# A change to a kernel

A Trainium2 kernel in Tile for eight cores. Each change is traced through the code before it is run; then its result is given, and at the end why.

## The inputs

From the reference program:

~~~python
D_MODEL = 1024
BATCH = 1
SEQ = 1024
DEPTH = 1
DEC_BATCH = 1
DEC_SEQ = 256
PAST_LEN = 128
D_MIX = D_MODEL
HEAD_DIM = 64
D_ATTN = D_MIX // 2
N_HEADS = D_ATTN // HEAD_DIM
N_KV_HEADS = 2
Q_PER_KV = N_HEADS // N_KV_HEADS
D_KV = N_KV_HEADS * HEAD_DIM
D_CONV = D_MIX - D_ATTN
CONV_WIDTH = 31
CONV_PAD = CONV_WIDTH // 2
D_IN = D_ATTN + 2 * D_KV + 2 * D_CONV
N_EXPERTS = 16
CAPACITY_FACTOR = 2
D_EXPERT = D_MODEL
GRID_W = 64
ROPE_THETA = 10000.0
ROPE_AXIS_DIM = HEAD_DIM // 2
Q_BLOCK = 128
EPS = 1e-6
kernel_name = "hybrid_conformer_axialgqa_ec_moe_encoder"
_drawn_inputs = setup_float32
def setup_float32(seed: int = 0) -> dict:
    key = jax.random.key(0)
    ks = jax.random.split(key, 24)
    f32 = jnp.float32
    nrm = lambda k, shape, sc: jax.random.normal(k, shape, f32) * sc
    D = D_MODEL
    return {
        "x_prompt": nrm(ks[0], (BATCH, SEQ, D), 1.0),
        "x_sample": nrm(ks[1], (DEC_BATCH, DEC_SEQ, D), 1.0),
        "c_prompt": nrm(ks[2], (BATCH, D), 1.0),
        "c_sample": nrm(ks[3], (DEC_BATCH, D), 1.0),
        "ada_w": nrm(ks[4], (DEPTH, D, 6 * D), 0.5 * D ** -0.5),
        "ada_b": nrm(ks[5], (DEPTH, 6 * D), 0.02),
        "norm_mix": 1.0 + nrm(ks[6], (DEPTH, D), 0.05),
        "w_in": nrm(ks[7], (DEPTH, D, D_IN), D ** -0.5),
        "q_norm": 1.0 + nrm(ks[8], (DEPTH, HEAD_DIM), 0.05),
        "k_norm": 1.0 + nrm(ks[9], (DEPTH, HEAD_DIM), 0.05),
        "conv_w": nrm(ks[10], (DEPTH, CONV_WIDTH, 1, D_CONV), CONV_WIDTH ** -0.5),
        "conv_b": nrm(ks[11], (DEPTH, D_CONV), 0.02),
        "conv_ln_g": 1.0 + nrm(ks[12], (DEPTH, D_CONV), 0.05),
        "conv_ln_b": nrm(ks[13], (DEPTH, D_CONV), 0.02),
        "w_out": nrm(ks[14], (DEPTH, D_MIX, D), D_MIX ** -0.5),
        "norm_ffn": 1.0 + nrm(ks[15], (DEPTH, D), 0.05),
        "w_router": nrm(ks[16], (DEPTH, D, N_EXPERTS), D ** -0.5),
        "w_gate": nrm(ks[17], (DEPTH, N_EXPERTS, D, D_EXPERT), D ** -0.5),
        "w_up": nrm(ks[18], (DEPTH, N_EXPERTS, D, D_EXPERT), D ** -0.5),
        "w_down": nrm(ks[19], (DEPTH, N_EXPERTS, D_EXPERT, D), D_EXPERT ** -0.5),
    }
def setup_float32(seed=0):
    import zlib
    import numpy as np
    out = dict(_drawn_inputs(seed))
    spreads = {}
    factors = {'ada_b': 3.94,
     'norm_mix': 6.786,
     'q_norm': 8.0,
     'k_norm': 8.0,
     'conv_b': 8.0,
     'conv_ln_g': 7.046,
     'conv_ln_b': 8.0,
     'norm_ffn': 5.212}
    for name, (base, spread) in spreads.items():
        noise = np.random.default_rng([zlib.crc32(name.encode()), seed]).standard_normal(out[name].shape)
        drawn = base * np.exp(spread * noise) if base else spread * noise
        out[name] = __import__('jax').numpy.asarray(drawn.astype(out[name].dtype))
    for name, factor in factors.items():
        out[name] = (out[name] * factor).astype(out[name].dtype)
    return out
def setup_inputs():
    return {k: jnp.asarray(v).astype(jnp.bfloat16) for k, v in setup_float32(0).items()}
~~~

## The kernel

This version passes the check below. Parts that the changes do not touch are left out, as marked.

~~~python
import numpy as np
from concourse import mybir
import concourse.bass as bass
C8 = ("core_a", "core_b", "hbm")
BF, F32, F16, F32R, I32 = (mybir.dt.bfloat16, mybir.dt.float32, mybir.dt.float16,
                           mybir.dt.float32r, mybir.dt.int32)
A = mybir.AluOpType
AF = mybir.ActivationFunctionType
X = mybir.AxisListType.X
G8 = [list(range(8))]
def input_shard_spec():
    return {
# ... lines 13 to 21 left out
        "w_down": (None, C8, None, None),
    }
def _rope():
# ... lines 25 to 28 left out
    c = np.repeat(np.cos(ang), 2, axis=1).T
    s = np.repeat(np.sin(ang), 2, axis=1).T
    t = np.zeros((8, 128, 2, 160), np.float32)
    for r in range(8):
        own = np.concatenate([128 * r + np.arange(128), 32 * r + np.arange(32)])
        for i, m in enumerate((c, s)):
            t[r, :, i] = np.concatenate([m[:, own], m[:, own]], 0)
    return t
def kernel(tc, ins, outs):
    nc = tc.nc
    V, S, T, P, SY = nc.vector, nc.scalar, nc.tensor, nc.gpsimd, nc.sync
# ... lines 40 to 56 left out
    def bc(ap, shape):
        return ap.broadcast_to(shape)
    def after(inst, on):
        tc.add_manual_dep(inst.ins, on.ins.name, SYNC, reason="stage the loads")
        return inst
    def exchange(*moves):
        with tc.collective(replica_groups=G8, shared_outs=[m[0] for m in moves], sems=len(moves)) as cc:
            incs = [cc.remote_dma_broadcast_einops(o, i, remote_sem=s_, **{kind: pat})
                    for (o, i, kind, pat), s_ in zip(moves, cc.sems)]
            for (o, i, kind, pat), s_, n in zip(moves, cc.sems, incs):
                cc.wait_inc(s_, n, acquire=[o])
    A2A, AG = ("rearrange", "R p S f -> S p R f"), ("repeat", "R p f -> S p R f")
    with tc.sbuf_pool(name="wts", bufs=1) as wp, tc.sbuf_pool(name="per", bufs=1) as pp, \
            tc.tile_pool(name="dr", bufs=1, space=bass.MemoryType.DRAM) as dp:
        wo = wp.tile([128, 8, 1024], BF, name="wo")
        wg = [wp.tile([128, 8, 1024], BF, name="wg0"), None]
        wu = [wp.tile([128, 8, 1024], BF, name="wu0"), None]
        wd = [None, None]
        xo = pp.tile([128, 1024], BF, name="xo")
        xos = pp.tile([128, 256], BF, name="xos")
        md = pp.tile([128, 32, 2], F32, name="md")
        cst = pp.tile([128, 448], F32, name="cst")
        identf = pp.tile([128, 128], F32, name="identf")
        identh = pp.tile([128, 128], F16, name="identh")
        identb = pp.tile([128, 128], BF, name="identb")
        rcol = pp.tile([128, 74], F32, name="rcol")
        wr = pp.tile([128, 8, 16], BF, name="wr")
        idxb = pp.tile([128, 2], F32, name="idxb")
        tokc = pp.tile([128, 8], F32, name="tokc")
        rows_p = [pp.tile([128, 1024], F16, name=f"rowp{i}") for i in range(4)]
# ... lines 87 to 94 stand in the diff
            return S.activation(dst, tmp, AF.Exp, scale=-0.5)
        def wload(wt, src, c0, c1):
            return [SY.dma_start(out=wt[:, c:c + 2], in_=src.rearrange("(k p) f -> p k f", p=128)[:, c:c + 2])
                    for c in range(c0, c1, 2)]
        with tc.sbuf_pool(name="ph1", bufs=1) as q1:
            with tc.psum_pool(name="ps1", bufs=1) as psp:
                def b1(nm, dt=F32, n=512):
                    return psp.tile([128, n], dt, name=nm, tag="b1", bufs=8)
                S.preload_act_table_set("natural_log_exp_and_others")
# ... lines 104 to 117 stand in the diff
                    for i in range(n):
                        m = T.matmul(pw_[:, 0:w], lhsT=zz[:, 0:128], rhs=zz[:, 0:w], start=True, stop=True)
                        if dep is not None and i == 0:
                            after(m, dep)
                warm(b1("pw0"), 12)
                rc = q1.tile([128, 2], BF, name="rc")
                SY.dma_start(out=rc[:, 0:1], in_=ins["c_prompt"].rearrange("b p -> p b"))
                S.dma_start(out=rc[:, 1:2], in_=ins["c_sample"].rearrange("b p -> p b"))
                ada1 = q1.tile([128, 2048], BF, name="ada1")
                SY.dma_start(out=ada1[:], in_=ins["ada_w"][0][:, 0:2048])
                xs = q1.tile([32, 1024], BF, name="xs")
                SY.dma_start(out=xo[:], in_=ins["x_prompt"][0])
                SY.dma_start(out=xs[:], in_=ins["x_sample"][0])
                rows = q1.tile([74, 128], BF, name="rows")
                for a, n, nm in ((0, 8, "norm_mix"), (8, 8, "norm_ffn"), (16, 48, "ada_b"), (64, 4, "conv_ln_g"), (68, 4, "conv_ln_b")):
                    SY.dma_start(out=rows[a:a + n], in_=ins[nm][0].rearrange("(k p) -> k p", p=128))
                for i, nm in enumerate(("q_norm", "k_norm")):
                    SY.dma_start(out=rows[72 + i:73 + i].rearrange("p (h f) -> p h f", h=2),
                                 in_=bc(ins[nm][0:1, :].unsqueeze(1), [1, 2, 64]))
                SY.dma_start(out=cst[:], in_=const_d[:, :])
                rope = q1.tile([128, 2, 160], F32, name="rope")
                SY.dma_start(out=rope[:], in_=rope_d[bass.ds(pid, 1), :, :, :].rearrange("o p a b -> p (o a) b"))
                wrow = q1.tile([31, 64], BF, name="wrow")
                SY.dma_start(out=wrow[:], in_=ins["conv_w"][0].rearrange("w o c -> w (o c)"))
                cbr = q1.tile([1, 64], BF, name="cbr")
                SY.dma_start(out=cbr[:], in_=ins["conv_b"][0:1, :])
                S.dma_start(out=wr[:], in_=ins["w_router"][0].rearrange("(k p) e -> p k e", p=128))
                S.dma_start(out=idxb[:], in_=idx_d[bass.ds(pid, 1), :, :].rearrange("o p c -> p (o c)"))
                wv = ins["w_in"][0].rearrange("(k p) f -> p k f", p=128)
                wk = q1.tile([128, 8, 256], BF, name="wk")
                wq = q1.tile([128, 8, 512], BF, name="wq")
                wgt = q1.tile([128, 8, 512], BF, name="wgt")
                wvl = q1.tile([128, 8, 512], BF, name="wvl")
# ... lines 151 to 154 left out
                with tc.issue_after(idi.ins):
                    V.tensor_scalar(cl[:], rc[:], -80.0, None, op0=A.max)
                S.activation(cf[:], cl[:], AF.Exp, scale=-1.0)
                S.activation(cf[:], cf[:], AF.Ln, bias=1.0)
                sgi = S.activation(cf[:], cf[:], AF.Exp, scale=-1.0)
                V.tensor_tensor(sc[:], cf[:], rc[:], op=A.mult)
# ... lines 161 to 166 left out
                exchange((mall[:], modp[:], *AG))
                after(SY.dma_start(out=wk[:], in_=wv[:, :, 512:768]), modi)
                for c in range(0, 8, 4):
                    SY.dma_start(out=wq[:, c:c + 4], in_=wv[:, c:c + 4, 0:512])
                for c in range(0, 8, 4):
                    SY.dma_start(out=wgt[:, c:c + 4], in_=wv[:, c:c + 4, 1280:1792])
                for c in range(0, 8, 4):
                    SY.dma_start(out=wvl[:, c:c + 4], in_=wv[:, c:c + 4, 768:1280])
                for c in range(2):
                    SY.dma_start(out=ada2[:, 2048 * c:2048 * c + 2048], in_=ins["ada_w"][0][:, 2048 + 2048 * c:4096 + 2048 * c])
# ... lines 177 to 182 left out
                with tc.issue_after(sgi.ins):
                    S.activation(xn[:], xo[:], AF.Square, accum_out=ssq[:, 0:1])
                    S.activation(xns[:], xs[:], AF.Square, accum_out=ssq[0:32, 1:2])
                rsqrt(rst[:], lnt[:], ssq[:], 1.0 / 1024)
                V.tensor_scalar(xn[:], xo[:], rst[:, 0:1], None, op0=A.mult)
                xni = V.tensor_scalar(xns[:], xs[:], rst[0:32, 1:2], None, op0=A.mult)
                pr_ = b1("prow", BF, 1024)
                T.transpose(pr_[:, 0:74], rows[:], identb[0:74, 0:74])
                with tc.issue_after(xni.ins):
# ... lines 192 to 195 left out
                for k in range(8):
                    T.transpose(pxv(k)[:, 0:128], xn[:, 128 * k:128 * k + 128], identf[:])
                    T.transpose(pxv(k)[:, 128:160], xns[:, 128 * k:128 * k + 128], identf[0:32, 0:32])
                g2m = q1.tile([128, 128], F32R, name="g2m")
                hsr = q1.tile([128, 128], F32R, name="hsr")
                P.tensor_copy(g2m[:], cst[:, 0:128])
                P.tensor_copy(hsr[:], cst[:, 128:256])
                warm(b1("pw1"), 5, modi)
                md1 = q1.tile([128, 16, 2], F32, name="md1")
                gs = q1.tile([128, 8, 2], F32, name="gs")
                V.tensor_reduce(md1[:].rearrange("p a b -> p (a b)"), mall[:].rearrange("p r f -> p f r"), axis=X, op=A.add)
                V.tensor_tensor(md1[:], md1[:], bc(rcol[:, 16:32].unsqueeze(2), [128, 16, 2]), op=A.add)
                V.scalar_tensor_tensor(gs[:], md1[:, 8:16], 1.0, bc(rcol[:, 0:8].unsqueeze(2), [128, 8, 2]), op0=A.add, op1=A.mult)
                h32 = q1.tile([128, 8, 160], F32, name="h32", tag="h32", bufs=1)
                hh = q1.tile([128, 8, 160], F16, name="hh")
                hl = q1.tile([128, 8, 160], F16, name="hl")
                for k in range(8):
                    if k < 5:
                        S.activation(hh[:, k, 0:128], pxv(k)[:, 0:128], AF.Identity, scale=gs[:, k, 0:1], bias=md1[:, k, 0:1])
                    else:
                        V.tensor_scalar(hh[:, k, 0:128], pxv(k)[:, 0:128], gs[:, k, 0:1], md1[:, k, 0:1], op0=A.mult, op1=A.add)
                    V.tensor_scalar(h32[:, k, 128:160], pxv(k)[:, 128:160], gs[:, k, 1:2], md1[:, k, 1:2], op0=A.mult, op1=A.add)
                    if k % 4 == 3:
                        V.tensor_copy(hh[:, k - 3:k + 1, 128:160], h32[:, k - 3:k + 1, 128:160])
                for k in range(8):
                    if k < 5:
                        V.tensor_scalar(h32[:, k, 0:128], pxv(k)[:, 0:128], gs[:, k, 0:1], md1[:, k, 0:1], op0=A.mult, op1=A.add)
                    else:
                        S.activation(h32[:, k, 0:128], pxv(k)[:, 0:128], AF.Identity, scale=gs[:, k, 0:1], bias=md1[:, k, 0:1])
# ... lines 225 to 308 left out
            with tc.psum_pool(name="ps2", bufs=1, reuse_waits="tile") as psp:
# ... lines 310 to 416 left out
                for t in range(10):
                    iv = RVA[:, t, 0, 0:128] if t < 8 else vsm[:, 128 * (t - 8):128 * (t - 8) + 128]
                    T.transpose(pvt[:, 64 * t:64 * t + 64], iv, identh[0:64, 0:64])
                vcp = S.copy(vaug[:, :, 0:64], pvt[:, 0:640].rearrange("p (t f) -> p t f", t=10))
                for s in range(2):
                    (S.copy if s else P.tensor_copy)(A2[64 * s:64 * s + 64, 15 - s:15 - s + 1024].rearrange("p (r f) -> p r f", r=8), RVA[:, :, 1, 0:128])
                for s in range(2):
                    P.tensor_copy(A2[64 * s:64 * s + 64, 1071 - s:1071 - s + 256].rearrange("p (r f) -> p r f", r=8), RVA[:, :, 1, 128:160])
# ... lines 425 to 427 left out
                def stage(wt, src, c0, c1, on):
                    for i_ in wload(wt, src, c0, c1):
                        after(i_, on)
                stage(wo, ins["w_out"][0], 0, 4, vcp)
# ... lines 432 to 434 left out
                p2 = keys_exp(2)
                a0 = values(0, p0)
                stage(wo, ins["w_out"][0], 4, 8, a0)
# ... lines 438 to 440 left out
                a2 = values(2, p2)
                stage(wg[0], ins["w_gate"][0, 0], 0, 4, a2)
                conv([8, 9])
                exchange((Rc[:], mixc[:], *A2A), (Rsc[:], smixc[:], *A2A))
# ... lines 445 to 451 left out
                stage(wg[0], ins["w_gate"][0, 0], 4, 8, a4)
# ... lines 453 to 458 left out
                for i, (n, r_, y_) in enumerate(((128, Rc, yn), (32, Rsc, yns))):
# ... lines 460 to 462 left out
                for i, (n, r_, y_) in enumerate(((128, Rc, yn), (32, Rsc, yns))):
                    yni = V.tensor_scalar(y_[:], r_[:].rearrange("p a b -> p (a b)"), mv[0:n, i, 0:1], rl[0:n, i:i + 1],
                                          op0=A.subtract, op1=A.mult)
                pyv = Mt[:, 0:320].bitcast(F16).rearrange("p (c f) -> p c f", c=4)
                for c in range(4):
                    T.transpose(pyv[:, c, 0:128], yn[:, 128 * c:128 * c + 128], identh[:])
                    T.transpose(pyv[:, c, 128:160], yns[:, 128 * c:128 * c + 128], identh[0:32, 0:32])
                yf = q1.tile([128, 4, 160], F32, name="yf")[:]
                ye_ = q1.tile([128, 8, 160], F32, name="ye_", tag="h32", bufs=1)[:, 0:4]
                for c in range(4):
                    if c % 2:
                        S.activation(yf[:, c], pyv[:, c], AF.Identity, scale=rcol[:, 64 + c:65 + c], bias=rcol[:, 68 + c:69 + c])
                    else:
                        V.tensor_scalar(yf[:, c], pyv[:, c], rcol[:, 64 + c:65 + c], rcol[:, 68 + c:69 + c], op0=A.mult, op1=A.add)
                yci = V.tensor_scalar(ye_, yf, -80.0, None, op0=A.max)
                S.activation(ye_, ye_, AF.Exp, scale=-1.0)
                S.activation(ye_, ye_, AF.Ln, bias=1.0)
                S.activation(ye_, ye_, AF.Exp, scale=-1.0)
                V.tensor_tensor(mixT[:, 4:8], yf, ye_, op=A.mult)
                a6 = values(6, p6, yni)
                stage(wu[0], ins["w_up"][0, 0], 0, 4, a6)
                p8 = keys_exp(8)
                a8 = values(8, p8, yci)
                exchange((Ra[:], mixa[:], *A2A), (Rsa[:], smixa[:], *A2A))
                V.tensor_reduce(md[:].rearrange("p a b -> p (a b)"), mall2[:].rearrange("p r f -> p f r"), axis=X, op=A.add)
                V.tensor_tensor(md[:], md[:], bc(rcol[:, 32:64].unsqueeze(2), [128, 32, 2]), op=A.add)
                g2c = q1.tile([128, 8, 2], F16, name="g2c")
                V.scalar_tensor_tensor(g2c[:], md[:, 16:24], 1.0, bc(rcol[:, 8:16].unsqueeze(2), [128, 8, 2]), op0=A.add, op1=A.mult)
# ... lines 491 to 493 left out
                for i in (0, 1, 2, 3):
                    prw = pS2("prw", F16, 2048)
                    for k in range(8):
                        T.transpose(prw[:, 128 * k:128 * k + 128], bc(vecs[i][:, k, 0:1], [128, 128]), identh[:])
                    (V.tensor_copy if i == 0 else S.copy)(rows_p[i][:], prw[:, 0:1024])
                prs_ = pS2("prs_", F16, 2048)
                for i in range(3):
                    for k in range(8):
                        T.transpose(prs_[32 * (k // 2):32 * (k // 2) + 32, 256 * i + 128 * (k % 2):256 * i + 128 * (k % 2) + 128],
                                    bc(vecs[i][:, k, 1:2], [128, 32]), identh[:], tile_position=(0, 32 * (k // 2)))
                for i in range(3):
                    S.copy(rows_s[i][:], prs_[:, 256 * i:256 * i + 256])
                for g in range(4):
                    P.tensor_copy(xos[32 * g:32 * g + 32], xs[:, 256 * g:256 * g + 256])
                pav = Ot[:, 0:320].bitcast(F16).rearrange("p (c f) -> p c f", c=4)
                for c in range(4):
                    T.transpose(pav[:, c, 0:128], Ra[:].rearrange("p a b -> p (a b)")[:, 128 * c:128 * c + 128], identh[:])
                    T.transpose(pav[:, c, 128:160], Rsa[:].rearrange("p a b -> p (a b)")[:, 128 * c:128 * c + 128], identh[0:32, 0:32])
                wcp = V.tensor_copy(mixT[:, 0:4], pav)
                stage(wu[0], ins["w_up"][0, 0], 4, 8, wcp)
        with tc.sbuf_pool(name="ph2", bufs=1, reuse_waits="tile") as q2, tc.psum_pool(name="ps3", bufs=1, reuse_waits="tile") as psp:
            def ps2(nm):
                return psp.tile([128, 1024], F32, name=nm, tag="b2", bufs=2)
            def ps1(nm, dt=F32, n=512):
                return psp.tile([128, n], dt, name=nm, tag="b1", bufs=4)
            po_ = [ps1(f"po{c}") for c in range(2)]
            for ss in ((4, 5, 6, 7), (0, 1, 2, 3)):
                for c in range(2):
                    for s in ss:
                        T.matmul(po_[c][:], lhsT=mixT[:, s, 0:128], rhs=wo[:, s, 512 * c:512 * c + 512], start=(s == 4), stop=(s == 3))
            pos = ps1("pos")
            for s in (4, 5, 6, 7, 0, 1, 2, 3):
                for g in range(4):
                    T.matmul(pos[32 * g:32 * g + 32, 0:256], lhsT=mixT[:, s, 128:160], rhs=wo[:, s, 256 * g:256 * g + 256],
                             start=(s == 4), stop=(s == 3), tile_position=(0, 32 * g))
# ... lines 529 to 535 stand in the diff
            s2p = q2.tile([128, 1], F32, name="s2p")
            for c in range(2):
                hc = slice(512 * c, 512 * c + 512)
                V.tensor_tensor(x1[:, hc], po_[c][:], rows_p[0][:, hc], op=A.mult)
                V.tensor_tensor(x1[:, hc], x1[:, hc], xo[:, hc], op=A.add)
                S.activation(jk[:, hc], x1[:, hc], AF.Square, accum_out=s2[:, c:c + 1])
            V.tensor_tensor(s2[:, 3:4], s2[:, 0:1], s2[:, 1:2], op=A.add)
            r2 = q2.tile([128, 2], F32, name="r2")
            r2i = rsqrt(r2[:, 0:1], r2[:, 0:1], s2[:, 3:4], 1.0 / 1024)
            h2o = q2.tile([128, 1024], F16, name="h2o")
            h2so = q2.tile([128, 256], F16, name="h2so")
            h2n = q2.tile([32, 1024], F16, name="h2n")
            x1n = q2.tile([32, 8, 128], F16, name="x1n")
            x1h = q2.tile([128, 8, 128], F16, name="x1h")
            hts = q2.tile([128, 256], F32, name="hts")
            V.scalar_tensor_tensor(ht[:, 0:512], x1[:, 0:512], r2[:, 0:1], rows_p[1][:, 0:512], op0=A.mult, op1=A.mult)
            P.tensor_tensor(h2o[:, 0:512], ht[:, 0:512], rows_p[2][:, 0:512], op=A.add)
            V.scalar_tensor_tensor(ht[:, 512:1024], x1[:, 512:1024], r2[:, 0:1], rows_p[1][:, 512:1024], op0=A.mult, op1=A.mult)
            V.tensor_tensor(h2o[:, 512:1024], ht[:, 512:1024], rows_p[2][:, 512:1024], op=A.add)
            V.tensor_tensor(x1s[:], pos[:, 0:256], rows_s[0][:], op=A.mult)
            V.tensor_tensor(x1s[:], x1s[:], xos[:], op=A.add)
            with tc.issue_after(r2i.ins):
                S.activation(hts[:], x1s[:], AF.Square, accum_out=s2p[:])
            pss = ps1("pss")
            T.matmul(pss[:, 0:1], lhsT=cst[:, 256:384], rhs=s2p[:], start=True, stop=True)
            r2s = rsqrt(r2[:, 1:2], r2[:, 1:2], pss[:, 0:1], 1.0 / 1024)
            V.scalar_tensor_tensor(hts[:], x1s[:], r2[:, 1:2], rows_s[1][:], op0=A.mult, op1=A.mult)
            V.tensor_tensor(h2so[:], hts[:], rows_s[2][:], op=A.add)
            for g in range(4):
                V.tensor_copy(h2n[:, 256 * g:256 * g + 256], h2so[32 * g:32 * g + 32])
            with tc.issue_after(r2s.ins):
                S.copy(x1h[:].rearrange("p a b -> p (a b)"), x1)
                for g in range(4):
                    S.copy(x1n[:, 2 * g:2 * g + 2].rearrange("p a b -> p (a b)"), x1s[32 * g:32 * g + 32])
            h2T = q2.tile([128, 8, 128], F16, name="h2T")
            h2Ts = q2.tile([128, 8, 32], F16, name="h2Ts")
            for c in (1, 0):
                ph = ps1("ph", F16, 1024)
                for k in range(4 * c, 4 * c + 4):
                    T.transpose(ph[:, 128 * (k % 4):128 * (k % 4) + 128], h2o[:, 128 * k:128 * k + 128], identh[:])
                (V.tensor_copy if c else S.copy)(h2T[:, 4 * c:4 * c + 4].rearrange("p a b -> p (a b)"), ph[:, 0:512])
            phs = ps1("phs", F16, 1024)
            for k in range(8):
                T.transpose(phs[:, 32 * k:32 * k + 32], h2n[:, 128 * k:128 * k + 128], identh[0:32, 0:32])
            V.tensor_copy(h2Ts[:].rearrange("p a b -> p (a b)"), phs[:, 0:256])
            pl = ps1("pl")
# ... lines 582 to 587 left out
            V.memset(af[:], 0.0)
            mm = q2.tile([128, 2], F32, name="mm")
            sm = q2.tile([128, 2], F32, name="sm")
            kx = q2.tile([128, 8, 4], F32, name="kx")
            V.memset(kx[:], 0.0)
            for i, n in ((0, 128), (1, 32)):
                lv = pl[0:n, 16 * i:16 * i + 16]
                V.tensor_reduce(mm[0:n, i:i + 1], lv, axis=X, op=A.max, negate=True)
                S.activation(af[0:n, i], lv, AF.Exp, bias=mm[0:n, i:i + 1], accum_out=sm[0:n, i:i + 1])
                V.reciprocal(sm[0:n, i:i + 1], sm[0:n, i:i + 1])
                V.tensor_scalar(af[0:n, i], af[0:n, i], sm[0:n, i:i + 1], 1e-30, op0=A.mult, op1=A.max)
                kv_ = kx[0:n, :, 2 * i:2 * i + 2]
                V.tensor_scalar(af[0:n, i].bitcast(I32), af[0:n, i].bitcast(I32), -1024, None, op0=A.bitwise_and)
                V.tensor_tensor(kv_.bitcast(I32), af[0:n, i].bitcast(I32).rearrange("p (a b) -> p a b", b=2),
                                bc(idxb[0:n, i:i + 1].bitcast(I32).unsqueeze(2), [n, 8, 2]), op=A.bitwise_or)
            kr = q2.tile([128, 8, 4], F32, name="kr")
            ks = q2.tile([32, 8, 4], F32, name="ks")
            h2ab = q2.tile([128, 10, 8, 128], BF, name="h2ab", tag="h2a", bufs=1)
            h2a = h2ab[:, 0:8].bitcast(F16).rearrange("p a b c -> p a (b c)")
            sd = dp.tile([8, 32, 1024], F16, name="sd")
# ... lines 608 to 705 stand in the diff
                    V.tensor_copy(gi[:, e, :, 1], tokc[:])
                    V.tensor_copy(gis[:, e, :, 0], kcs[:, :, e])
                    V.tensor_copy(gis[:, e, :, 1], tokc[:, 0:2])
                    pg = ps1("pg")
                    for s in range(8):
                        T.matmul(pg[:, 0:2], lhsT=oh[:, e, s], rhs=gi[:, e, s], start=(s == 0), stop=(s == 7))
                    for h in range(2):
# ... lines 713 to 806 stand in the diff
                for (a, b), s_, i_ in zip(cuts, cc.sems, incs):
                    cc.wait_inc(s_, i_, acquire=[oall[:, a:b]])
            o0 = outs[0].rearrange("b (t p) d -> p (b t) d", p=128)
            o1 = outs[1].rearrange("b (t p) d -> p (b t) d", p=128)
            for t in range(0, 8, 2):
                (SY if t % 4 else S).dma_start(out=o0[:, t:t + 2], in_=oall[:, t:t + 2].rearrange("p t a b -> p t (a b)"))
            SY.dma_start(out=o1, in_=oall[:, 8:10].rearrange("p t a b -> p t (a b)"))
~~~

## The check

Each version is built for the chip and then run in the instruction-level simulator with its race detector on. The run must end, and the outputs must be finite and agree with the reference within bounds. A version can fail by a data race, a semaphore race, a deadlock, NaN or inf, wrong values, a read of memory that it has not written, or a refusal by the build. The simulator fills memory that was never written with NaN and refuses most reads of bytes that still belong to an earlier tile. Tile gives a tile its slot at its first write; tiles of one tag take their slots in the order in which the code first writes them, while other ready work may be reordered; a deadlock over slots is found when the kernel is built.

## Change 1, to the kernel above

~~~diff
--- before.py
+++ after.py
@@ -87,8 +87,8 @@
         rows_s = [pp.tile([128, 256], F16, name=f"rows{i}") for i in range(3)]
         mixT = pp.tile([128, 8, 160], F16, name="mixT")
         iota_s = pp.tile([128, 128], F16, name="iota_s")
+        iota_a = pp.tile([128, 128], F16, name="iota_a")
         iota_t = pp.tile([128, 1024], F16, name="iota_t")
-        onescol = pp.tile([128, 2], F16, name="onescol")
         eps = pp.tile([128, 1], F32, name="eps")
         def rsqrt(dst, tmp, src, scale):
             S.activation(tmp, src, AF.Ln, scale=scale, bias=eps[0:dst.shape[0]])
@@ -104,14 +104,13 @@
                 zz = pp.tile([128, 512], BF, name="zz")
                 V.memset(zz[:], 0.0)
                 V.memset(eps[:], 1e-6)
-                V.memset(onescol[:, 0:1], 1.0)
-                V.memset(onescol[:, 1:2], 0.5)
                 dif = q1.tile([128, 128], F32, name="dif")
                 P.iota(dif[:], pattern=[[1, 128]], base=0, channel_multiplier=-1, allow_small_or_imprecise_dtypes=True)
                 V.tensor_scalar(identf[:], dif[:], 0.0, None, op0=A.is_equal)
                 V.tensor_copy(identb[:], identf[:])
                 idi = V.tensor_copy(identh[:], identf[:])
                 P.iota(iota_s[:], pattern=[[1, 128]], base=0, channel_multiplier=0, allow_small_or_imprecise_dtypes=True)
+                P.iota(iota_a[:], pattern=[[-2, 128]], base=1023, channel_multiplier=0, allow_small_or_imprecise_dtypes=True)
                 P.iota(iota_t[:], pattern=[[1, 1024]], base=0, channel_multiplier=0, allow_small_or_imprecise_dtypes=True)
                 P.iota(tokc[:], pattern=[[128, 8]], base=0, channel_multiplier=1, allow_small_or_imprecise_dtypes=True)
                 def warm(pw_, n, dep=None, w=512):
@@ -529,7 +528,7 @@
             for nm, w_ in (("w_gate", wg), ("w_up", wu)):
                 w_[1] = q2.tile([128, 8, 1024], BF, name=nm + "1")
             stage(wg[1], ins["w_gate"][0, 1], 0, 8, wcp)
-            xh = q2.tile([128, 2, 1024], F32, name="xh", tag="krow", bufs=1)
+            xh = q2.tile([128, 2, 1024], F32, name="xh")
             x1, ht, jk = xh[:, 0], xh[:, 1], xh[:, 1]
             x1s = q2.tile([128, 256], F32, name="x1s")
             s2 = q2.tile([128, 4], F32, name="s2")
@@ -608,98 +607,94 @@
             x1r = q2.tile([128, 8, 128], F16, name="x1r")
             x1rs = q2.tile([32, 8, 128], F16, name="x1rs")
             exchange((kr[:], kx[:], *A2A), (ks[:], kx[0:32], *A2A), (h2a, h2o[:], *AG),
-                     (sd[:], h2n[:], "repeat", "R p f -> S R p f"), (x1r[:], x1h[:], *A2A), (x1rs[:], x1n[:], *A2A))
+                     (sd[:], h2n[:], "repeat", "R p f -> S R p f"))
             kcs = q2.tile([128, 2, 2], F32, name="kcs")
             h2s = q2.tile([128, 2, 1024], F16, name="h2s")
             SY.dma_start(out=h2s[:], in_=sd[:].rearrange("(h s) t d -> (s t) h d", h=2))
-            krs = q2.tile([128, 2, 256], F32, name="krs")
-            krow = q2.tile([128, 2, 1024], F32, name="krow", tag="krow", bufs=1)
+            krs = q2.tile([1, 512], F32, name="krs")
             oh = q2.tile([128, 2, 8, 128], F16, name="oh")
             gi = q2.tile([128, 2, 8, 2], F16, name="gi")
             rk = q2.tile([128, 2, 8], F32, name="rk")
+            V.memset(rk[:], 0.0)
             ohs = q2.tile([128, 2, 2, 32], F16, name="ohs")
             gis = q2.tile([128, 2, 2, 2], F16, name="gis")
             rks = q2.tile([128, 2, 2], F32, name="rks")
-            cms = q2.tile([128, 2, 2, 256], BF, name="cms")
+            V.memset(rks[:], 0.0)
             xe = q2.tile([128, 2, 8, 160], F16, name="xe")
             sl_own = q2.tile([128, 2, 2], F32, name="sl_own")
             sls_own = q2.tile([32, 2, 2], F32, name="sls_own")
-            cm = q2.tile([128, 8, 1024], BF, name="cm", tag="cm", bufs=1)
-            NA = 3
-            def keyrow(e):
-                pk = [ps1("pk") for _ in range(2)]
+            jv = q2.tile([128, 1024], BF, name="jv")
+            ja = q2.tile([128, 1024], BF, name="ja")
+            ON_ACT = (1, 3, 5, 7, 6)
+            order = (0, 1, 2, 3, 5, 4, 7, 6)
+            pk = [ps2(f"pk{e}") for e in range(2)]
+            for e in range(2):
                 for s in range(8):
-                    T.transpose(pk[s // 4][:, 128 * (s % 4):128 * (s % 4) + 128], bc(kr[:, s, e:e + 1], [128, 128]), identf[:])
-                S.copy(krow[:, e, 0:512], pk[0][:])
-                return (V.tensor_copy if e == 0 else S.copy)(krow[:, e, 512:1024], pk[1][:])
-            def compare(e, s):
-                if s < NA:
-                    return S.activation(cm[:, s], krow[:, e], AF.Sign, scale=-1.0, bias=kr[:, s, e:e + 1])
-                return V.tensor_scalar(cm[:, s], krow[:, e], kr[:, s, e:e + 1], None, op0=A.is_lt)
-            order = (3, 0, 4, 5, 1, 6, 2, 7)
-            def count(e):
-                prk = ps1("prk")
-                for n, s in enumerate(order):
-                    for it in range(8):
-                        T.matmul(prk[:, it:it + 1], lhsT=cm[:, s, 128 * it:128 * it + 128],
-                                 rhs=onescol[:, 1:2] if s < NA else onescol[:, 0:1],
-                                 start=(n == 0 and it == 0), stop=(n == 7), skip_group_check=True)
-                V.tensor_scalar(rk[:, e, 0:NA], prk[:, 0:NA], 64.0 * NA - 0.5, None, op0=A.add)
-                V.tensor_scalar(rk[:, e, NA:8], prk[:, NA:8], 64.0 * NA, None, op0=A.add)
-                for s in range(8):
-                    o_ = V.tensor_scalar(oh[:, e, s], iota_s[:], rk[:, e, s:s + 1], None, op0=A.is_equal)
-                return o_
-            def gather(e):
-                for k2 in range(4):
-                    pxe = ps1("pxe")
-                    pv2 = pxe[:, 0:320].rearrange("p (a c) -> p a c", a=2)
-                    for a in range(2):
-                        k = 2 * k2 + a
-                        for s in range(8):
-                            T.matmul(pv2[:, a, 0:128], lhsT=h2a[:, s, 128 * k:128 * k + 128], rhs=oh[:, e, s], start=(s == 0), stop=(s == 7))
-                        for h in range(2):
-                            T.matmul(pv2[:, a, 128:160], lhsT=h2s[:, h, 128 * k:128 * k + 128], rhs=ohs[:, e, h], start=(h == 0), stop=(h == 1))
-                    if k2 % 2:
-                        V.tensor_copy(xe[:, e, 2 * k2:2 * k2 + 2], pv2)
-                    else:
-                        S.copy(xe[:, e, 2 * k2:2 * k2 + 2], pv2)
-            krc = keyrow(0)
+                    krc = T.transpose(pk[e][:, 128 * s:128 * s + 128], bc(kr[:, s, e:e + 1], [128, 128]), identf[:])
             wd[0] = wo
+            wd[1] = q2.tile([128, 8, 1024], BF, name="wd1")
+            stage(wd[0], ins["w_down"][0, 0], 0, 8, krc)
             stage(wu[1], ins["w_up"][0, 1], 0, 8, krc)
-            stage(wd[0], ins["w_down"][0, 0], 0, 8, krc)
-            wp_ = ps1("wp_")
-            warm(wp_, 12, krc)
-            for s in order:
-                compare(0, s)
-            o0 = count(0)
-            keyrow(1)
+            stage(wd[1], ins["w_down"][0, 1], 0, 8, krc)
             pks = ps1("pks")
             for e in range(2):
                 for s in range(8):
                     T.transpose(pks[:, 256 * e + 32 * s:256 * e + 32 * s + 32], bc(ks[:, s, 2 + e:3 + e], [32, 128]), identf[0:32, 0:32])
-            S.copy(krs[:].rearrange("p a b -> p (a b)"), pks[:])
+            def compare(e, s):
+                if s in ON_ACT:
+                    return S.activation(ja[:], pk[e][:], AF.Sign, scale=-1.0, bias=kr[:, s, e:e + 1], accum_out=rk[:, e, s:s + 1])
+                return V.tensor_scalar(jv[:], pk[e][:], kr[:, s, e:e + 1], 0.0, op0=A.is_gt, op1=A.add, accum_out=rk[:, e, s:s + 1])
+            def onehot(e, s):
+                return V.tensor_scalar(oh[:, e, s], (iota_a if s in ON_ACT else iota_s)[:], rk[:, e, s:s + 1], None, op0=A.is_equal)
+            def ranks(e):
+                for s in (1, 3, 5):
+                    compare(e, s)
+                for s in (7, 6):
+                    la = compare(e, s)
+                compare(e, 0)
+                compare(e, 2)
+                onehot(e, 0)
+                onehot(e, 1)
+                onehot(e, 2)
+                compare(e, 4)
+                for s in (3, 5, 4, 7, 6):
+                    lv = onehot(e, s)
+                return la, lv
+            def gather(e):
+                if e == 0:
+                    bk = [ps1("pxe")[:] for _ in range(4)]
+                else:
+                    b2_ = [ps2("pxe2") for _ in range(2)]
+                    bk = [b2_[i // 2][:, 512 * (i % 2):512 * (i % 2) + 512] for i in range(4)]
+                pv2 = [b_[:, 0:320].rearrange("p (a c) -> p a c", a=2) for b_ in bk]
+                for n, s in enumerate(order):
+                    for k in range(8):
+                        T.matmul(pv2[k // 2][:, k % 2, 0:128], lhsT=h2a[:, s, 128 * k:128 * k + 128], rhs=oh[:, e, s],
+                                 start=(n == 0 and k % 2 == 0), stop=(n == 7), skip_group_check=True)
+                for k in range(8):
+                    for h in range(2):
+                        T.matmul(pv2[k // 2][:, k % 2, 128:160], lhsT=h2s[:, h, 128 * k:128 * k + 128], rhs=ohs[:, e, h],
+                                 start=False, stop=(h == 1), skip_group_check=True)
+                r = []
+                for k2 in range(4):
+                    r.append((S.copy if k2 % 2 else V.tensor_copy)(xe[:, e, 2 * k2:2 * k2 + 2], pv2[k2]))
+                return r[3], r[2]
+            la, lv = ranks(0)
+            warm(ps1("wp_"), 5)
+            with tc.issue_after(la.ins):
+                S.copy(krs[:], pks[0:1])
             pkc = ps1("pkc")
             for e in range(2):
                 for h in range(2):
-                    T.transpose(pkc[:, 2 * h + e:2 * h + e + 1], krs[0:1, e, 128 * h:128 * h + 128], identf[0:1, 0:1])
-            V.tensor_copy(kcs[:].rearrange("p a b -> p (a b)"), pkc[:, 0:4])
-            prs = ps1("prs")
+                    T.transpose(pkc[:, 2 * h + e:2 * h + e + 1], krs[0:1, 256 * e + 128 * h:256 * e + 128 * h + 128], identf[0:1, 0:1])
+            with tc.issue_after(lv.ins):
+                V.tensor_copy(kcs[:].rearrange("p a b -> p (a b)"), pkc[:, 0:4])
             for e in range(2):
                 for h in range(2):
-                    with tc.issue_after(o0.ins):
-                        V.tensor_scalar(cms[:, e, h], krs[:, e], kcs[:, h, e:e + 1], None, op0=A.is_lt)
-                for it in range(2):
-                    for h in range(2):
-                        T.matmul(prs[:, 2 * e + it:2 * e + it + 1], lhsT=cms[:, e, h, 128 * it:128 * it + 128],
-                                 rhs=onescol[:, 0:1], start=(h == 0), stop=(h == 1))
-            V.tensor_copy(rks[:].rearrange("p a b -> p (a b)"), prs[:, 0:4])
-            for e in range(2):
-                for h in range(2):
+                    V.tensor_scalar(jv[:, 0:256], pks[:, 256 * e:256 * e + 256], kcs[:, h, e:e + 1], 0.0, op0=A.is_gt, op1=A.add,
+                                    accum_out=rks[:, e, h:h + 1])
                     V.tensor_scalar(ohs[:, e, h], iota_s[:, 0:32], rks[:, e, h:h + 1], None, op0=A.is_equal)
-            gather(0)
-            for s in order:
-                compare(1, s)
-            count(1)
+            ca, cv = gather(0)
             def slots():
                 for e in range(2):
                     V.tensor_copy(gi[:, e, :, 0], kr[:, :, e])
@@ -713,94 +708,110 @@
                         T.matmul(pg[0:32, 4:6], lhsT=ohs[:, e, h], rhs=gis[:, e, h], start=(h == 0), stop=(h == 1))
                     V.tensor_copy(sl_own[:, e], pg[:, 0:2])
                     V.tensor_copy(sls_own[:, e], pg[0:32, 4:6])
-            gather(1)
-            slots()
-            wd[1] = q2.tile([128, 8, 1024], BF, name="wd1", tag="cm", bufs=1)
-            stage(wd[1], ins["w_down"][0, 1], 0, 8, krc)
-            sl_all = q2.tile([128, 8, 4], F32, name="sl_all")
-            sls_d = dp.tile([8, 32, 4], F32, name="sls_d")
-            exchange((sl_all[:], sl_own[:].rearrange("p a b -> p (a b)"), *AG),
-                     (sls_d[:], sls_own[:].rearrange("p a b -> p (a b)"), "repeat", "R p f -> S R p f"))
-            sls = q2.tile([128, 4, 2], F32, name="sls")
-            for s in range(2):
-                for e in range(2):
-                    SY.dma_start(out=sls[64 * s + 32 * e:64 * s + 32 * e + 32],
-                                in_=sls_d[:].rearrange("(q s) t (e c) -> s e t q c", s=2, e=2)[s, e])
-            ysend = q2.tile([128, 8, 320], BF, name="ysend")
-            yr = q2.tile([128, 8, 320], BF, name="yr")
             g2s = q2.tile([128, 8], F32, name="g2s")
             V.tensor_copy(g2s[:], md[:, 24:32, 1])
-            for e in range(2):
-                hid = q2.tile([128, 8, 160], BF, name="hid", tag="hid", bufs=2)
+            ys = [q2.tile([128, 8, 160], BF, name=f"ys{e}") for e in range(2)]
+            yr = [q2.tile([128, 8, 160], BF, name=f"yr{e}") for e in range(2)]
+            hid = [q2.tile([128, 8, 160], BF, name=f"hid{e}") for e in range(2)]
+            def gate_up(e, behind=None):
                 for f in range(8):
                     pgu = ps1("pgu")
                     for k in range(8):
                         T.matmul(pgu[:, 0:160], lhsT=wg[e][:, k, 128 * f:128 * f + 128], rhs=xe[:, e, k], start=(k == 0), stop=(k == 7))
                     for k in range(8):
-                        T.matmul(pgu[:, 160:320], lhsT=wu[e][:, k, 128 * f:128 * f + 128], rhs=xe[:, e, k], start=(k == 0), stop=(k == 7))
-                    sg = q2.tile([128, 160], F32, name="sg", tag="sg", bufs=2)
+                        m = T.matmul(pgu[:, 160:320], lhsT=wu[e][:, k, 128 * f:128 * f + 128], rhs=xe[:, e, k], start=(k == 0), stop=(k == 7))
+                    sg = q2.tile([128, 160], F32, name="sg", tag="sg", bufs=4)
                     S.activation(sg[:], pgu[:, 0:160], AF.Silu)
-                    V.tensor_tensor(hid[:, f], pgu[:, 160:320], sg[:], op=A.mult)
+                    V.tensor_tensor(hid[e][:, f], pgu[:, 160:320], sg[:], op=A.mult)
+                return m
+            def down(e):
                 pyd = ps2("pyd")
                 for c in range(2):
                     for f in range(8):
-                        T.matmul(pyd[:, 512 * c:512 * c + 512], lhsT=hid[:, f, 0:128], rhs=wd[e][:, f, 512 * c:512 * c + 512],
+                        T.matmul(pyd[:, 512 * c:512 * c + 512], lhsT=hid[e][:, f, 0:128], rhs=wd[e][:, f, 512 * c:512 * c + 512],
                                  start=(f == 0), stop=(f == 7))
-                V.tensor_tensor(ysend[:, :, 128 * e:128 * e + 128], pyd[:].rearrange("p (r d) -> p r d", r=8),
-                                rows_p[3][:].rearrange("p (r d) -> p r d", r=8), op=A.mult)
+                    V.tensor_tensor(ys[e][:, 4 * c:4 * c + 4, 0:128], pyd[:, 512 * c:512 * c + 512].rearrange("p (r d) -> p r d", r=4),
+                                    rows_p[3][:, 512 * c:512 * c + 512].rearrange("p (r d) -> p r d", r=4), op=A.mult)
                 pys = ps1("pys")
                 for k in range(8):
                     for f in range(8):
-                        T.matmul(pys[:, 32 * k:32 * k + 32], lhsT=wd[e][:, f, 128 * k:128 * k + 128], rhs=hid[:, f, 128:160],
+                        T.matmul(pys[:, 32 * k:32 * k + 32], lhsT=wd[e][:, f, 128 * k:128 * k + 128], rhs=hid[e][:, f, 128:160],
                                  start=(f == 0), stop=(f == 7))
-                V.tensor_tensor(ysend[:, :, 256 + 32 * e:288 + 32 * e], pys[:, 0:256].rearrange("p (k c) -> p k c", k=8),
+                V.tensor_tensor(ys[e][:, :, 128:160], pys[:, 0:256].rearrange("p (k c) -> p k c", k=8),
                                 bc(g2s[:].unsqueeze(2), [128, 8, 32]), op=A.mult)
-            with tc.collective(replica_groups=G8, shared_outs=[yr[:]], sems=1) as cc:
-                (s0,) = cc.sems
-                i0 = cc.remote_dma_broadcast_einops(yr[:], ysend[:], remote_sem=s0, rearrange="R p S f -> S p R f")
-                cc.wait_inc(s0, i0, acquire=[yr[:]])
+            sl_all = q2.tile([128, 8, 4], F32, name="sl_all")
+            sls_d = dp.tile([8, 32, 4], F32, name="sls_d")
+            sls = q2.tile([128, 2, 4], F32, name="sls")
+            with tc.issue_after(ca.ins), tc.issue_after(cv.ins):
+                ranks(1)
+            gate_up(0)
+            gather(1)
+            slots()
+            exchange((sl_all[:], sl_own[:].rearrange("p a b -> p (a b)"), *AG),
+                     (sls_d[:], sls_own[:].rearrange("p a b -> p (a b)"), "repeat", "R p f -> S R p f"),
+                     (x1r[:], x1h[:], *A2A), (x1rs[:], x1n[:], *A2A))
+            SY.dma_start(out=sls[:], in_=sls_d[:].rearrange("(h r) t x -> (r t) h x", h=2))
+            down(0)
+            exchange((yr[0][:], ys[0][:], *A2A))
+            gate_up(1)
+            down(1)
             Gh = [wg[0], wu[0]]
             slv = sl_all[:].rearrange("p r (e c) -> p (r e) c", c=2)
             Gv = [w[:].bitcast(F16).rearrange("p a (b c) -> p (a b) c", b=2) for w in Gh]
-            for h in range(2):
-                for e in range(16):
-                    V.tensor_scalar(Gv[h][:, e], iota_t[:, 512 * h:512 * h + 512], slv[:, e, 1:2], slv[:, e, 0:1],
+            Gs = q2.tile([128, 2, 2, 256], F16, name="Gs")
+            for p2 in range(2):
+                for h in range(2):
+                    for e in range(p2, 16, 2):
+                        V.tensor_scalar(Gv[h][:, e], iota_t[:, 512 * h:512 * h + 512], slv[:, e, 1:2], slv[:, e, 0:1],
+                                        op0=A.is_equal, op1=A.mult)
+                for h in range(2):
+                    V.tensor_scalar(Gs[:, p2, h], iota_t[:, 0:256], sls[:, h, 2 * p2 + 1:2 * p2 + 2], sls[:, h, 2 * p2:2 * p2 + 1],
                                     op0=A.is_equal, op1=A.mult)
-            Gs = q2.tile([128, 4, 256], F16, name="Gs")
-            for q in range(4):
-                V.tensor_scalar(Gs[:, q], iota_t[:, 0:256], sls[:, q, 1:2], sls[:, q, 0:1], op0=A.is_equal, op1=A.mult)
-            ysT = q2.tile([128, 4, 128], F16, name="ysT")
-            yst_in = q2.tile([128, 8, 64], BF, name="yst_in")
-            V.tensor_copy(yst_in[:], yr[:, :, 256:320])
-            pyt = ps1("pyt", BF, 1024)
-            for q in range(4):
-                T.transpose(pyt[:, 128 * q:128 * q + 128], yst_in[:, 2 * q:2 * q + 2].rearrange("p a b -> p (a b)"), identb[:])
-            V.tensor_copy(ysT[:].rearrange("p a b -> p (a b)"), pyt[:, 0:512])
+            exchange((yr[1][:], ys[1][:], *A2A))
             osl = q2.tile([128, 10, 128], BF, name="osl")
             sel4 = q2.tile([32, 4, 128], F16, name="sel4")
-            V.memset(sel4[:], 0.0)
+            P.memset(sel4[:], 0.0)
             for j in range(4):
-                V.tensor_copy(sel4[:, j, 32 * j:32 * j + 32], identh[0:32, 0:32])
+                P.tensor_copy(sel4[:, j, 32 * j:32 * j + 32], identh[0:32, 0:32])
             oall = q2.tile([128, 10, 8, 128], BF, name="oall", tag="h2a", bufs=1)
-            for b in range(2):
-                pf = ps1("pf")
+            pf = ps2("pf")
+            pfs = ps1("pfs")
+            ysT = q2.tile([128, 2, 2, 128], F16, name="ysT")
+            def sample_rows(e):
+                yst = q2.tile([128, 8, 32], BF, name=f"yst{e}")
+                V.tensor_copy(yst[:], yr[e][:, :, 128:160])
+                pyt = ps1("pyt", BF, 1024)
+                for h in range(2):
+                    T.transpose(pyt[:, 128 * h:128 * h + 128], yst[:, 4 * h:4 * h + 4].rearrange("p a b -> p (a b)"), identb[:])
+                S.copy(ysT[:, e].rearrange("p a b -> p (a b)"), pyt[:, 0:256])
+            def sample_sum(e):
+                for t in range(2):
+                    for h in range(2):
+                        T.matmul(pfs[:, 128 * t:128 * t + 128], lhsT=Gs[:, e, h, 128 * t:128 * t + 128], rhs=ysT[:, e, h],
+                                 start=False, stop=(e == 1 and h == 1), skip_group_check=True)
+            def prompt_sum(e, t):
+                for r in range(8):
+                    T.matmul(pf[:, 128 * t:128 * t + 128], lhsT=Gv[t // 4][:, 2 * r + e, 128 * (t % 4):128 * (t % 4) + 128],
+                             rhs=yr[e][:, r, 0:128], start=False, stop=(e == 1 and r == 7), skip_group_check=True)
+            for t in range(8):
+                T.matmul(pf[:, 128 * t:128 * t + 128], lhsT=identh[:], rhs=x1r[:, t], start=(t % 4 == 0), stop=False, skip_group_check=True)
+            for t in range(2):
                 for j in range(4):
-                    t = 4 * b + j
-                    for e in range(16):
-                        T.matmul(pf[:, 128 * j:128 * j + 128], lhsT=Gv[b][:, e, 128 * j:128 * j + 128],
-                                 rhs=yr[:, e // 2, 128 * (e % 2):128 * (e % 2) + 128], start=(e == 0), stop=False)
-                    T.matmul(pf[:, 128 * j:128 * j + 128], lhsT=identh[:], rhs=x1r[:, t], start=False, stop=True)
-                V.tensor_copy(osl[:, 4 * b:4 * b + 4], pf[:].rearrange("p (a b) -> p a b", a=4))
-            pf = ps1("pf")
-            for t in range(2):
-                for q in range(4):
-                    T.matmul(pf[:, 128 * t:128 * t + 128], lhsT=Gs[:, q, 128 * t:128 * t + 128], rhs=ysT[:, q],
-                             start=(q == 0), stop=False)
-                for j in range(4):
-                    T.matmul(pf[:, 128 * t:128 * t + 128], lhsT=sel4[:, j], rhs=x1rs[:, 4 * t + j], start=False, stop=(j == 3))
-            V.tensor_copy(osl[:, 8:10], pf[:, 0:256].rearrange("p (a b) -> p a b", a=2))
-            cuts = [(0, 4), (4, 8), (8, 10)]
-            with tc.collective(replica_groups=G8, shared_outs=[oall[:]], sems=3) as cc:
+                    T.matmul(pfs[:, 128 * t:128 * t + 128], lhsT=sel4[:, j], rhs=x1rs[:, 4 * t + j], start=(t == 0 and j == 0), stop=False,
+                             skip_group_check=True)
+            sample_rows(0)
+            for t in range(8):
+                prompt_sum(0, t)
+            sample_sum(0)
+            sample_rows(1)
+            for t in range(8):
+                prompt_sum(1, t)
+                if t % 2:
+                    (V.tensor_copy if t % 4 == 1 else S.copy)(osl[:, t - 1:t + 1], pf[:, 128 * t - 128:128 * t + 128].rearrange("p (a b) -> p a b", a=2))
+            sample_sum(1)
+            V.tensor_copy(osl[:, 8:10], pfs[:, 0:256].rearrange("p (a b) -> p a b", a=2))
+            cuts = [(2 * i, 2 * i + 2) for i in range(5)]
+            with tc.collective(replica_groups=G8, shared_outs=[oall[:]], sems=5) as cc:
                 incs = []
                 for (a, b), s_ in zip(cuts, cc.sems):
                     incs.append(cc.remote_dma_broadcast_einops(oall[:, a:b], osl[:, a:b], remote_sem=s_, repeat="R p t d -> S p t R d"))
~~~

### Trace

1. Hunks in order.
   - `onescol` goes, `iota_a` (F16, 128 values from 1023 in steps of -2) comes.
   - `xh` loses tag `krow`.
   - The middle hunk drops `krow`, `cms`, `cm`. Ranks come from `accum_out` over `pk[e]` (tag b2, two banks each). `gather` becomes s-outer with a single bank clear. `x1r`/`x1rs` move to a later exchange.
   - The last hunk splits `ysend`/`yr` per expert, sets `sg` to bufs=4, lays out `sls`/`Gs`/`ysT` anew, makes `pf` a b2 tile seeded by `x1r`, and uses five cuts.

2. Does the ScalarE rank match its one-hot? `S.activation(ja[:], pk[e][:], AF.Sign, scale=-1.0, bias=kr[...], accum_out=rk...)` sums sign(own - other). With g larger keys and 1023-g smaller, the sum is 1023-2g. `iota_a[i]` is 1023-2i, so g=0 gives 1023 (i=0), g=5 gives 1013 (i=5), g=127 gives 769 (i=127). All are odd integers below 2048, exact in F16. For g=128 the sum is 767, which matches nothing. VectorE counts `is_gt`, which is g, against `iota_s`. Keys are distinct through the or-ed `idxb`. At the 1e-30 floor the difference of neighbours is about 2^-123, still normal, so Sign sees it.

3. Who writes `rk` first? `V.memset(rk[:], 0.0)`, then one accumulator column per (e, s): 1, 3, 5, 7, 6 on ScalarE and 0, 2, 4 on VectorE, all eight. `onehot` covers 0, 1, 2 and then 3, 5, 4, 7, 6. The accumulator is F32, so the BF junk outputs do not limit it; `jv` is written only by VectorE and `ja` only by ScalarE.

4. Both engines read `pk[e]`. The Trainium skill's PSUM page says even two reads on one bank and quadrant collide. Tile serializes same-bank accesses of two engines within a tensor, so these are ordered. `pk[e]` is 1024 F32, two banks; the Trainium skill's advanced page allows one instruction to read several banks.

5. PSUM slots. Tag b2 has two slots of two banks, b1 four of one: eight banks. b2 order: pk0, pk1, pxe2, pxe2, pyd, pyd, pf. The pxe2 tiles wait for the `pk` readers, which end with `ranks(1)`, before `gather(1)` in code. b1: pl, pks, wp_, pkc, then four pxe. Those need pks, wp_ and pkc free. The last pks reader is the sample compare, ahead of `gather(0)`. pgu follows the pxe copies. `pfs` comes after the second `pys`, with pyt after it. No tile waits for a later one.

6. Edges. `krs` waits on `la`, which is ScalarE (s=6). `kcs` waits on `lv`, which is VectorE. `gather` returns `r[3], r[2]`: index 3 is `S.copy`, index 2 `V.tensor_copy`; `ranks(1)` sits behind them on each engine. `gather(0)` needs only e=0 data. No cycle.

7. Does the single clear in `gather` hold? Bank k//2 holds k even at columns 0-159 and k odd at 160-319. n=0, k=0 has start=True and clears the bank; k=1 with start=False overwrites; columns 128:160 overwrite on their first matmul and add on the second. The last trip, n=7, adds. Could the samples of `gather(1)`, whose `ohs[:, 1]` is ready early, overtake the clear? Tile keeps bank-level dependencies, with queue order between two TensorE instructions, so they stay behind it.

8. `pf`: t=0 and t=4 have start=True, each opening its 512-column bank; the other t overwrite cleared bits. The `prompt_sum` calls then add 16 terms onto the same columns. Copies at t=1, 5 (VectorE) and 3, 7 (ScalarE) read finished pairs; the next t in that bank is ordered by the bank tracking. `pfs` opens at t=0, j=0; t=1 overwrites, then four terms are added per t.

9. Sample layout. `sls_d` "(h r) t x -> (r t) h x" puts core 4h+r, slot t at partition 32r+t, with x=2e+c. `Gs[:, p2, h]` uses column 2·p2+1 as token and 2·p2 as weight. `ysT[:, e, h]` transposes `yst[:, 4h:4h+4]`, row 32r+t. They agree. For prompts, `Gv` index 2r+e goes with `yr[e][:, r, 0:128]`, which agrees with `slv` (r e).

10. Sample ranks: `pks` holds 256e+32s; `krs` [1,512] copies partition 0. `pkc` column 2h+e fills `kcs[:, h, e]`, the index read. `rks` then feeds `ohs`.

11. Reuse. `wd[0] = wo` is reloaded after its readers by tracked dependencies. `Gv` overwrites `wg[0]`/`wu[0]` after `gate_up(0)`. `oall` takes tag h2a after `gather(1)`, and remote writes are declared through `shared_outs`. `x1r` is filled by the slots exchange before the seed matmuls. `sel4` moves to GpSimd, SBUF only, which is legal.

12. Space. Growth: jv and ja 4096, sg 1280, iota_a 256; loss: cms 2048, onescol 4; net 3580 bytes. Visible totals:
   - wts 49152.
   - per 22100.
   - ph2: wg1/wu1 32768, xh 8192, h2ab 20480, wd1 16384, xe, ys, yr and hid 5120 each, h2s, oh and jv+ja 4096 each, about 39 KB of the rest, 141500 in all counting `af` as 128.
   - Sum 212752, against about 208 KiB.

   The margin is at most about 240 bytes. Rounding small tiles to 32 bytes would use roughly all of it. The Trainium skill gives the usable size only as about 208 KiB, and lines 40-56 and 582-587 are left out, so this stays a real risk without a proof.

13. Weighing. Ranks, one-hots, accumulation flags, slots and layouts close. The riskiest new access is the shared read of `pk[e]` by ScalarE and VectorE, closed by Tile's same-bank serialization. The one open point is the tight SBUF total, which would be a build refusal. The forecast is a pass, with refusal for space as the main alternative.

Verdict before the run: it passes the check (chance of passing: 70 in 100).

### Result

The version was refused by the build.

~~~text
ValueError: Not enough space for pool "ph2" with 138.375 kb per partition, max_allocated=0 in MemoryType.SB. There was 138.1875 kb per partition left
Pool allocated at kernel.py:566
~~~

## Trying a fix

Step 12 named this risk. Pool `ph2` asks for 138.375 kb where 138.1875 kb is left: 192 bytes over. A repair must free that much; `Gs` (2048 bytes), first written long after `hts` (1024 bytes) is last read, can share its slot, leaving the new buffering whole.

~~~diff
--- before.py
+++ after.py
@@ -547,5 +547,5 @@
             x1n = q2.tile([32, 8, 128], F16, name="x1n")
             x1h = q2.tile([128, 8, 128], F16, name="x1h")
-            hts = q2.tile([128, 256], F32, name="hts")
+            hts = q2.tile([128, 256], F32, name="hts", tag="hts", bufs=1)
             V.scalar_tensor_tensor(ht[:, 0:512], x1[:, 0:512], r2[:, 0:1], rows_p[1][:, 0:512], op0=A.mult, op1=A.mult)
             P.tensor_tensor(h2o[:, 0:512], ht[:, 0:512], rows_p[2][:, 0:512], op=A.add)
@@ -759,5 +759,5 @@
             slv = sl_all[:].rearrange("p r (e c) -> p (r e) c", c=2)
             Gv = [w[:].bitcast(F16).rearrange("p a (b c) -> p (a b) c", b=2) for w in Gh]
-            Gs = q2.tile([128, 2, 2, 256], F16, name="Gs")
+            Gs = q2.tile([128, 2, 2, 256], F16, name="Gs", tag="hts", bufs=1)
             for p2 in range(2):
                 for h in range(2):
~~~

The shared slot takes 2048 bytes instead of 3072, so `ph2` falls by 1 kb to 137.375 kb, under the 138.1875 kb left. `Gs` waits for the last read of `hts`, which forms `h2so` before the first key exchange, so no cycle arises. The main risk left is a second fault that the space refusal hid, in the accumulated ranks or the open PSUM groups. Chance of passing: 83 in 100.

The patched version passed the check.

The build accepts the pool and the check passes, so the shared slot cures the fault and hides no second one; the patched version was not run on a chip. It gives up nothing of the change: `Gs` depends on `sls`, which is filled long after `hts` is last read, and `jv`, `ja` and the four `sg` buffers stay. `krs`, also 2048 bytes, could have shared the slot instead.

## Why change 1 failed

Everything a pool reserves must fit in what the earlier pools leave, and the build's message states both figures. Each tile counts padded to 32 bytes per partition. Before the change 3360 bytes were free: `ph2` grows by 3328 padded bytes, and the pool "per" takes 224 more, 256 for `iota_a` less 32 for `onescol`. That slack of the earlier kernel protected it.

On a chip. The build refuses this version, so no program exists and nothing reaches a chip.

The trace in hindsight. Step 12 reached the right place and closed it too lightly. Its ph2 sum, "141500 in all", and "per 22100" are right as unpadded bytes. Its item "about 39 KB of the rest" is false: the tiles it names make 110592 bytes, so the rest of the 141500 is 30908, about 30 KB. It then wrote "Rounding small tiles to 32 bytes would use roughly all of it" without doing the rounding.

In ph2, `s2`, `s2p`, `r2`, `mm`, `sm`, `kcs`, `gis`, `rks`, `sl_own` and `sls_own` gain 196 bytes. In "per", `rcol`, `idxb` and `eps` gain 76. That is 272 against a margin of at most about 240, so the visible totals already overrun 208 KiB by 32 bytes. The other 160 bytes of the shortfall match no printed tile.

The growth "3580 bytes" was also unpadded; `onescol` frees 32, not 4, which gives 3552. Step 13 then treated the space as a risk only and forecast a pass. The run of the patched version shows no second fault.

To carry over. When a change adds tiles or raises `bufs` and the SBUF total comes within a few hundred bytes of the limit, round every tile up to a multiple of 32 bytes per partition before comparing; here the rounding alone, 272 bytes, exceeded the margin.
